# A change to a kernel

A Trainium2 kernel in Tile. Each change is traced through the code before it is run; then its result is given, and at the end why.

## The inputs

From the reference program:

~~~python
D_MODEL = 1024
BATCH = 1
SEQ = 256
DEPTH = 1
GRID_W = 64
CTX_LEN = 256
N_HEADS = 8
N_KV_HEADS = 2
Q_PER_KV = N_HEADS // N_KV_HEADS
HEAD_DIM = 64
ATTN_WIDTH = N_HEADS * HEAD_DIM
KV_WIDTH = N_KV_HEADS * HEAD_DIM
WINDOW = 128
ATTN_BLOCK = 128
SGU_HEADS = 8
SGU_HEAD_DIM = 64
SGU_WIDTH = SGU_HEADS * SGU_HEAD_DIM
SGU_CHUNK = 128
MIX_WIDTH = ATTN_WIDTH + SGU_WIDTH
KV_START = ATTN_WIDTH
KV_END = ATTN_WIDTH + 2 * KV_WIDTH
IN_WIDTH = KV_END + 2 * SGU_WIDTH
N_EXPERTS = 32
TOP_K = 4
D_FF_EXPERT = 1024
SWIGLU_LIMIT = 7.0
SWIGLU_ALPHA = 1.702
MOE_BLOCK = 256
ROPE_THETA = 10000.0
EPS = 1e-6
N_MOD = 6
kernel_name = "hybrid_swa_sgu_moe_dit_block"
_drawn_inputs = setup_inputs
def setup_inputs(seed: int = 0) -> dict:
    key = jax.random.key(seed)
    ks = jax.random.split(key, 27)
    f32 = jnp.float32
    def nrm(k, shape, scale):
        return jax.random.normal(k, shape, f32) * scale
    def gain(k, shape):
        return 1.0 + 0.02 * jax.random.normal(k, shape, f32)
    L = DEPTH
    return {
        "x": nrm(ks[0], (BATCH, SEQ, D_MODEL), 1.0),
        "c": nrm(ks[1], (BATCH, D_MODEL), 1.0),
        "ctx": nrm(ks[2], (BATCH, CTX_LEN, D_MODEL), 1.0),
        "c_ctx": nrm(ks[3], (D_MODEL,), 1.0),
        "w_ada": nrm(ks[4], (L, D_MODEL, N_MOD * D_MODEL), 0.5 * D_MODEL ** -0.5),
        "b_ada": nrm(ks[5], (L, N_MOD * D_MODEL), 0.02),
        "g_pre_mix": gain(ks[6], (L, D_MODEL)),
        "g_post_mix": gain(ks[7], (L, D_MODEL)),
        "g_pre_ffn": gain(ks[8], (L, D_MODEL)),
        "g_post_ffn": gain(ks[9], (L, D_MODEL)),
        "w_in": nrm(ks[10], (L, D_MODEL, IN_WIDTH), D_MODEL ** -0.5),
        "b_in": nrm(ks[11], (L, IN_WIDTH), 0.02),
        "attn_sink": nrm(ks[12], (L, N_HEADS), 0.5),
        "sgu_ln_g": gain(ks[13], (L, SGU_WIDTH)),
        "sgu_ln_b": nrm(ks[14], (L, SGU_WIDTH), 0.02),
        "sgu_w": nrm(ks[15], (L, SGU_HEADS, SGU_CHUNK, SGU_CHUNK), SGU_CHUNK ** -0.5),
        "sgu_b": gain(ks[16], (L, SGU_HEADS, SGU_CHUNK)),
        "g_attn_out": gain(ks[17], (L, ATTN_WIDTH)),
        "g_sgu_out": gain(ks[18], (L, SGU_WIDTH)),
        "w_out": nrm(ks[19], (L, MIX_WIDTH, D_MODEL), MIX_WIDTH ** -0.5),
        "b_out": nrm(ks[20], (L, D_MODEL), 0.02),
        "w_router": nrm(ks[21], (L, D_MODEL, N_EXPERTS), D_MODEL ** -0.5),
        "b_router": nrm(ks[22], (L, N_EXPERTS), 0.01),
        "w_gate_up": nrm(ks[23], (L, N_EXPERTS, D_MODEL, 2 * D_FF_EXPERT), D_MODEL ** -0.5),
        "b_gate_up": nrm(ks[24], (L, N_EXPERTS, 2 * D_FF_EXPERT), 0.02),
        "w_down": nrm(ks[25], (L, N_EXPERTS, D_FF_EXPERT, D_MODEL), D_FF_EXPERT ** -0.5),
        "b_down": nrm(ks[26], (L, N_EXPERTS, D_MODEL), 0.02),
    }
def setup_inputs(seed=0):
    import zlib
    import numpy as np
    out = dict(_drawn_inputs(seed))
    spreads = {}
    factors = {'g_pre_mix': 3.45,
     'g_post_mix': 3.133,
     'g_post_ffn': 8.0,
     'attn_sink': 8.0,
     'sgu_ln_g': 5.034,
     'sgu_ln_b': 4.182,
     'sgu_b': 8.0,
     'g_attn_out': 6.46,
     'g_sgu_out': 4.519,
     'b_out': 4.286,
     'b_router': 3.298,
     'b_gate_up': 8.0,
     'b_down': 8.0}
    for name, (base, spread) in spreads.items():
        noise = np.random.default_rng([zlib.crc32(name.encode()), seed]).standard_normal(out[name].shape)
        drawn = base * np.exp(spread * noise) if base else spread * noise
        out[name] = jnp.asarray(drawn.astype(out[name].dtype))
    for name, factor in factors.items():
        out[name] = (out[name] * factor).astype(out[name].dtype)
    return out
~~~

## The kernel

This version passes the check below. Parts that the changes do not touch are left out, as marked.

~~~python
# ... lines 1 to 4 stand in the diff
import concourse.tile as tile
from concourse import mybir
from concourse.bass_utils import run_bass_kernel_spmd
from concourse._compat import with_exitstack
F32 = mybir.dt.float32
BF16 = mybir.dt.bfloat16
FR = mybir.dt.float32r
I32 = mybir.dt.int32
AF = mybir.ActivationFunctionType
ALU = mybir.AluOpType
AX = mybir.AxisListType
ET = mybir.EngineType
P = 128
D = 1024
T = 256
KD = D // P
HEADS = 8
HD = 64
NE = 32
SL = 64
SM = 32
# ... lines 26 to 32 stand in the diff
C_ID, C_COS, C_SIN, C_IOTA, C_TRI, C_E96, C_W = 0, 128, 256, 384, 448, 576, 608
V_ADA, V_GPM, V_GPF, V_GQM, V_GQF, V_GA, V_GS, V_SB, V_C, V_CC, V_N = 0, 48, 56, 64, 72, 80, 84, 88, 96, 104, 112
R_BIN, R_LNG, R_LNB, R_BR, R_SINK, R_BOUT, R_N = 0, 1792, 2304, 2816, 2848, 2856, 3880
PLAN = """
first first bcast first@5 first first first split0 xin00@2 xin01@7 xin01 mod0@0 xin00 split0 xin10@3 first xin10
split0 mod0 mod0@7 split0 acc@6 bias mod0 bias bias bias bias bias split0 mod0 xin11@7 bias proj0 mod0 ada2 xin11
bias proj0 bias split0 bias bias bias bias bias bias bias split1 split1 proj0 split1 split0 split0 proj0 win1 mod1@7
split1 proj1 proj0 split2 mod1 split2 lctx split2 proj0 split1 split1 mod1@7 split2 mod1 mod1 split1 proj1 proj1
split3 mod2@7 split3 ada3 split2 split1 proj1 proj1 proj2 split2 mod2 split3 mod1 split3 cnorm mod2@7 proj2 proj3
split2 proj2 proj1 proj2 split3 win2 cnorm proj3 split2 split3 mod2 mod2 proj3 proj2 split3 split3 split4 proj3
proj3 proj3 cnorm mod3@7 split4 mod2 split4 proj2 split4 mod3 mod3@7 proj4 cnorm proj4 proj4 win3 cnorm split4 lws
split4 mod3 split4 split4 split5 split5 split5 split5 bparts proj4 cin01@7 bcast proj5 split5 split6 cin01 proj4
adb0 mod3 proj5 proj4 split6 split5 split5 proj5 cnorm split6 mod3 split7 split7 cin00@7 split6 split5 cin00 split7
split7 split6 proj5 proj6 lwr proj5 proj5 proj7 split6 split6 split7 proj7 cin10@7 cin00 split7 proj7 split7 cin00
cin10 proj6 cin01 split7 proj7 adb1 proj7 cin11@7 proj6 cin10 cin01 split6 proj7 cin11 oproj proj6 proj6 qrope0
proj6 ev_sv0 cin10 krope0 adb2 ev_sv1 cin11 kc0@7 gsv0 ev_su1 gsv1 qrope1 ev_su0 gsu1 cin11 qrope1 kc1 qrope0 kT00@2
kc1 kc0 oscore rest@1 q1@3 krope1 ckey1 gsv0 gsv0 kT01@4 ckey0 gsv1 q0@0 rest gsv0 kT10 ckey1 ckey0 q1 norm0 rest
kT20 adb3 kT11 q1 gsu1 kT30 q1 kT21 kT31 gsv1 q0 q0 key0 adc0 key1 rest rest gsu1 wsT1@7 oprobs gsu0 rest q0 key0
key1 rest norm0 rest gsv1 norm0 q0 ev_v gsu1 gsu0 sc002@0 q1 wsT1 sc001@2 norm1 sc002 wsT0@7 gsu0 sc003@4 braw sc001
sc011@6 norm0 sc000@3 sc003 wsT0 norm0 sc013@5 norm1 sc000 rest rest@1 soft00 soft00 soft00 sgu0@7 bparts sc011
soft00 soft00 rest gsu0 norm1 sgu0 sc010@1 rest@2 rest sc010 sc012@4 sc013 norm1 bparts sc012 soft01 sc100@7 soft00
soft01 adc1 rest@3 soft00 scale2@2 scale2 ring soft00 sgu0 soft01 soft00 norm1 soft00 wo1 soft01 soft01 soft00
pt003@0 sc102@4 sc101@1 rest bparts bparts pt003 sc102 pt000@5 pt000 pt002@3 sc100 sc103@6 sc101 sc103 pt001@0
pt000@5 soft01 bparts sgu0 pt003 soft01 pt002 scale2 bparts soft10 soft01 soft10 soft01 soft01 soft10 pt001 sgu1@2
pt002 soft01 soft10 rterms@3 bparts pt001 soft10 ring sgu1 bparts rterms pt010@4 pt011@7 sgu0@2 soft10 pt013@0
bparts sgu0 sc110@3 sc113@1 pt011 pt012@6 pt011 bparts sgu0 pt013 bparts soft10 soft10 pt013 bparts sgu0 rterms
sc112@7 pt012 pt010 w011@0 sc110 bparts sc111@2 bparts pt010 soft10 sc112 bparts sgu1 soft10 bparts pt012 sc113
sc111 w011 soft11 soft11 soft11 attn0 attn0 wo0 soft11 bparts w010@6 soft10 w010 bparts bparts soft11 soft11 w011
pt100@5 attn0@1 w010 soft11 attn0 pt100 scale2@2 w001@1 scale2 pt101@6 pt103@3 soft11 sgu1 pt103 pt100@0 sgu1@4 w001
pt103 pt101 pt102@2 attn0 pt101 soft11 w000@6 bparts sgu1 sgu1 pt102 soft11 soft11 pt110@7 pt110 w000 pt110 pt102
pt112@7 w001 w000 res0 sgu1 res0 pt113@3 pt113 w110@4 pt112 pt113 pt112 pt111@6 gate00 w111@7 gate01 pt111 res0 w111
ring res0 pt111 attn1 attn1 w110 res0 w110 res0 w111 res0 attn1@2 w100@5 w100 attn1 ring w101@3 w101 rx0@6 res0
rterms attn1 rx1@7 w100 res0 res1 rx0 w101 rx0@2 res1 res0 gate10 rx1 r01@7 ring res1 ring r00@1 rx1 r00 ring res1
gate11 late res1 ring ring r01 res1 gub1@3 ring r00@4 res1 r01 top0 res1 rm0@5 rm1@6 rm0 top0@4 res1 top0 rm0@7
gub0@5 hot0 rm1 res1 rm1 late top1 x1@4 x0@0 top1@2 top1 hot1 counts@2 bdn top0 x0 x1 top0 x0 x0 top1 x1 x0 x1 top0
x1 top1 x1 top1 x0 counts
"""
@with_exitstack
def kernel_body(
    ctx: ExitStack,
    tc: tile.TileContext,
    x: bass.AP,
    cx: bass.AP,
    vecs: bass.AP,
    rows: bass.AP,
    cst: bass.AP,
    w_ada: bass.AP,
    w_in: bass.AP,
    w_out: bass.AP,
    sgu_w: bass.AP,
    w_router: bass.AP,
    w_gate_up: bass.AP,
    b_gate_up: bass.AP,
    w_down: bass.AP,
    b_down: bass.AP,
    out: bass.AP,
):
    nc = tc.nc
    class InOrder:
        def __init__(self, engine):
            self.engine = engine
        def __getattr__(self, name):
            call = getattr(self.engine, name)
            def issue(*args, **kwargs):
# ... lines 97 to 102 stand in the diff
    ring = ctx.enter_context(tc.tile_pool(name="ring", bufs=1))
    keep = ctx.enter_context(tc.tile_pool(name="keep", bufs=1))
    psum = ctx.enter_context(tc.tile_pool(name="psum", bufs=1, space=bass.MemoryType.PSUM))
    serial = [0]
    def slot(i, name, dt=F32):
        return ring.tile([P, 4096], dt, tag=f"s{i}", name=name)
    def slot_halves(i, name, dt=F32):
        if i == SPLIT:
            return [ring.tile([P, 2048], dt, tag=f"s{i}{h}", name=f"{name}_{h}") for h in "ab"]
        w = slot(i, name, dt)
        return [w[:, 0:2048], w[:, 2048:4096], w]
    def bank(i, name="pb"):
        serial[0] += 1
        return psum.tile([P, 512], F32, tag=f"b{i}", name=f"{name}_{serial[0]}")
    def load(dst, src):
        SY.dma_start(out=dst, in_=src)
    def rsqrt_steps(pool, v, tag, bufs=1, eng=None):
        eng = eng or V
        serial[0] += 1
        w4 = pool.tile([P, 4], F32, tag=tag, name=f"{tag}_{serial[0]}", bufs=bufs)
        y, t, va, vb = (w4[:, i:i + 1] for i in range(4))
        def start():
            V.tensor_scalar(out=t.bitcast(I32), in0=v.bitcast(I32), scalar1=1, scalar2=None,
                            op0=ALU.arith_shift_right)
            V.tensor_scalar(out=y.bitcast(I32), in0=t.bitcast(I32), scalar1=-1, scalar2=MAGIC,
                            op0=ALU.mult, op1=ALU.add)
            eng.tensor_scalar(out=va, in0=v, scalar1=0.25, scalar2=None, op0=ALU.mult)
            eng.tensor_scalar(out=vb, in0=v, scalar1=0.0625, scalar2=None, op0=ALU.mult)
        def square(w):
            return lambda: eng.scalar_tensor_tensor(out=t, in0=y, scalar=w[:, 0:1], in1=y, op0=ALU.mult, op1=ALU.mult)
        def correct():
            eng.scalar_tensor_tensor(out=y, in0=t, scalar=-3.0, in1=y, op0=ALU.add, op1=ALU.mult)
        return y, [start] + [f for w in (v, va, vb) for f in (square(w), correct)]
    def bc(ap, shape):
        return ap.to_broadcast(shape)
    def stt(out, in0, scalar, in1, op0, op1, eng=None):
        (eng or V).scalar_tensor_tensor(out=out, in0=in0, scalar=scalar, in1=in1, op0=op0, op1=op1)
    def ts(out, in0, s1, s2=None, op0=ALU.mult, op1=ALU.add, eng=None):
        if s2 is None:
            (eng or V).tensor_scalar(out=out, in0=in0, scalar1=s1, scalar2=None, op0=op0)
        else:
            (eng or V).tensor_scalar(out=out, in0=in0, scalar1=s1, scalar2=s2, op0=op0, op1=op1)
    def tt(out, in0, in1, op, eng=None):
        (eng or V).tensor_tensor(out=out, in0=in0, in1=in1, op=op)
    MUL, ADD, SUB = ALU.mult, ALU.add, ALU.subtract
    pre_ctx = ExitStack()
    pre = pre_ctx.enter_context(tc.tile_pool(name="pre", bufs=1))
    def tmp(name, shape=None, dt=F32, bufs=3):
        serial[0] += 1
        return pre.tile(shape or [P, 512], dt, tag="tmp" if shape is None else name, name=f"{name}_{serial[0]}",
                        bufs=bufs)
    vrow = tmp("PT", [P, 512], bufs=2)[0:V_N, 0:P]
    load(vrow, vecs)
    xs = keep.tile([P, 2, D], F32, name="xs")
    for t in range(2):
        load(xs[:, t, :], x[P * t:P * t + P, :])
    cs = keep.tile([P, C_W], F32, name="cs")
    load(cs, cst)
    ident = cs[:, C_ID:C_ID + P]
    ada = []
    win = [None] * KD
    def load_ada(i):
        a = slot(i % 2, f"ada{i}").rearrange("p (k c) -> p k c", k=KD)
        src = w_ada.rearrange("(k p) c -> p k c", p=P)
        load(a[:, :, 0:256], src[:, :, 256 * i:256 * i + 256])
        load(a[:, :, 256:512], src[:, :, D + 256 * i:D + 256 * i + 256])
        ada.append(a)
# ... lines 170 to 214 left out
    tiles = {}
    def step(name, pieces):
        steps[name] = pieces
# ... lines 218 to 224 left out
        tiles[name] = bank(place[0], "acckx" if name == "kx" else "".join(map(str, name)))
        return tiles[name]
    def put(dst, src, eng=S):
        eng = place[1] or eng
        if eng is S:
# ... lines 230 to 234 left out
    def inverse_root(v, tag, factor, out=None):
# ... lines 236 to 243 left out
        for w in (v, va, vb):
            ts(t, y, w[:, 0:1], y[:, 0:1], MUL, MUL, eng=G)
            ts(y, t, -3.0, y[:, 0:1], ADD, MUL, eng=G)
        out = y if out is None else out
# ... lines 248 to 250 left out
    def first():
        G.memset(ones, 1.0)
        G.memset(sc, 0.0)
        G.memset(m4, 3.0e38)
        G.memset(browr[:, 0:3584].bitcast(F32), 0.0)
        yield
        for t in range(2):
            S.activation(xn[1][:, t, :], xs[:, t, :], AF.Square, accum_out=nsq[t])
        S.copy(brow0[:, 0, :], rowt[:, R_BIN:R_BIN + 1792])
        yield
        PE.transpose(psum_tile("vT")[:, 0:V_N], vrow, ident[0:V_N, 0:V_N])
        yield
        V.tensor_copy(out=onesr, in_=bc(ident[:, 0:1], [P, P]))
        zin = []
        for t in range(2):
            ts(nsq[t], nsq[t], 1.0 / D, EPS)
            zin.append(rsqrt_steps(pre, nsq[t], "rx", bufs=2))
            zin[t][1][0]()
        for a, b in zip(zin[0][1][1:], zin[1][1][1:]):
            a()
            b()
        V.tensor_copy(out=vT, in_=tiles["vT"][:, 0:V_N])
        yield
        S.activation(th16, vT[:, V_C:V_C + 16], AF.Tanh, scale=0.5)
        yield
        ts(xn[0][:, 0, :], xs[:, 0, :], zin[0][0][:, 0:1], -0.125, MUL, MUL)
        stt(th16, th16, 1.0, vT[:, V_C:V_C + 16], ADD, MUL)
        ts(sc[:, :, 0:2], th16.rearrange("p (r k) -> p k r", r=2), 0.5)
        ts(xn[0][:, 1, :], xs[:, 1, :], zin[1][0][:, 0:1], -0.125, MUL, MUL)
        yield
        tt(brow0[:, 1, :], rowt[:, R_BIN:R_BIN + 1792], brow0[:, 0, :].bitcast(F32), SUB)
    def broadcasts():
# ... lines 283 to 288 left out
        tt(seln, id4[:, 0, :], id4[:, 1, :], ADD, eng=G)
# ... lines 290 to 304 left out
    def modulation(i):
# ... lines 306 to 319 left out
        tt(m, pm2[:, 0:8].rearrange("p (g b r) -> p g b r", g=2, b=2), bc(bcol.unsqueeze(3), [P, 2, 2, 2]), ADD)
        a = pre.tile([P, 2, 2], F32, tag="a1", name=f"a1_{i}", bufs=4)
        gcol = vT[:, V_GPM + 2 * i:V_GPM + 2 * i + 2]
        stt(a, m[:, 1], 1.0, bc(gcol.unsqueeze(2), [P, 2, 2]), ADD, MUL)
        mT[i], a1[i] = m, a
        for k in (2 * i, 2 * i + 1):
            ts(hT[:, k, :], hT[:, k, :], a[:, k % 2, 0:1], m[:, 0, k % 2, 0:1], MUL, ADD)
        yield
        for k in (2 * i, 2 * i + 1):
            xsp[k] = tmp(("tmp", "PT")[i % 2], [P, 2, T], FR, bufs=3 - i % 2)
# ... lines 330 to 348 left out
        PE.matmul(out, lhsT=lhsT, rhs=rhs, start=n == 1, stop=n == total, skip_group_check=True)
# ... lines 350 to 370 left out
    def context_norm():
# ... lines 372 to 375 left out
        for t in range(2):
            ts(nsq[2 + t], nsq[2 + t], 1.0 / D, EPS)
            zs_.append((yield from inverse_root(nsq[2 + t], "rx", 1.0)))
        for t in range(2):
            yield
            z = zs_[t]
            if (place[1] or S) is S:
# ... lines 383 to 385 left out
    def context_in(t, q):
# ... lines 387 to 392 left out
        for j in range(4):
            k = 4 * q + j
            ts(cT[:, k, r], pb[:, P * j:P * j + P], a1[k // 2][:, k % 2, 1:2], mT[k // 2][:, 0, k % 2, 1:2], MUL, ADD)
# ... lines 396 to 413 left out
    def mod_columns(pt_, msb, i, fin):
# ... lines 415 to 417 left out
        tt(fin.rearrange("p (n c) -> p n c", n=2), pt_[:, 0:8].rearrange("p (c n) -> p n c", n=2),
           adav[:, 8 * i:8 * i + 8].rearrange("p (n c) -> p n c", n=2), ADD)
# ... lines 420 to 469 left out
    def load_chunk(e, j):
        if j < 4:
            return load_weights(e, 2, [(slice(0, 2048), w_gate_up[e, 256 * j:256 * j + 256, :])])
        return load_weights(e, 4, [(slice(0, D), w_down[e, 512 * (j - 4):512 * (j - 3), :])])
# ... lines 474 to 477 left out
    def load_gt2(j):
        gt2_parts.append(load_mod(5, j, slot(order[cursor[0] % NSLOT], f"adg{j}")))
        cursor[0] += 1
    todo = [(load_chunk, (e, j)) for e in range(NE) for j in range(6 if e < NE - 2 else 4)]
# ... lines 482 to 484 left out
    def load_more(n):
        for load_one, args in todo[loaded[0]:loaded[0] + n]:
            w = load_one(*args)
            if w is not None:
                chunks.setdefault(args[0], []).append(w)
        loaded[0] += n
    def load_ring():
        while True:
            load_more(1)
# ... lines 494 to 530 left out
    def key_rope(t):
# ... lines 532 to 536 left out
        tt(kdup(t).rearrange("p (v u d) -> p v u d", v=2, u=2), dup4(ta), dup4(tb), ADD)
# ... lines 538 to 551 left out
    def context_key(t):
        tt(tiles["kv"][:, 2 + t, :], tiles["acckc"][:, 256 * t:256 * t + 256], bkv, ADD)
# ... lines 554 to 566 left out
    def query_rope(t):
# ... lines 568 to 574 left out
        tt(q, q, heads4(tb), ADD)
# ... lines 576 to 593 left out
    def gelu(key, t):
# ... lines 595 to 603 left out
        stt(dst, a, 1.0, dst, ADD, MUL, eng=place[1])
    def sgu_norm(t):
# ... lines 606 to 612 left out
        z = yield from inverse_root(vv, "rl", 0.5)
# ... lines 614 to 618 left out
        tt(v, v, lnb, ADD, eng=place[1] or G)
# ... lines 620 to 627 left out
        PE.matmul(pb, lhsT=w, rhs=tiles["kh"][v], start=True, stop=False)
        PE.matmul(pb, lhsT=w, rhs=tiles["kl"][v], start=False, stop=False)
# ... lines 630 to 636 left out
    def soft(t, a):
# ... lines 638 to 640 left out
        stt(esk[:, t, c4], sink8[:, c4], 0.125, nm[:, t, c4], MUL, ADD)
# ... lines 642 to 649 left out
        tt(den[:, t, c4], den[:, t, c4], esk[:, t, c4], ADD)
        V.reciprocal(out=den[:, t, c4], in_=den[:, t, c4])
        for i in range(4):
# ... lines 653 to 655 left out
            if (place[1] or V) is S:
# ... lines 657 to 674 left out
    def attn_out(t):
# ... lines 676 to 688 left out
        za[t] = yield from inverse_root(v, "ra", 1.0)
    def sgu(t):
# ... lines 691 to 697 left out
        tt(m.rearrange("p (h d) -> p h d", h=HEADS), pb.rearrange("p (h d) -> p h d", h=HEADS),
           bc(vT[:, V_SB:V_SB + 8].unsqueeze(2), [P, HEADS, HD]), ADD)
# ... lines 700 to 710 left out
        zs[t] = yield from inverse_root(sv, "rs", 0.5)
# ... lines 712 to 715 left out
    def w_out_half(t, i, n):
# ... lines 717 to 722 left out
        if i == 1:
            stt(mixt[t][:, halves[n]], pb, zs[t][:, 0:1], bob[:, halves[n]], MUL, ADD)
        else:
            stt(mixt[t][:, halves[n]], pb, za[t][:, 0:1], mixt[t][:, halves[n]], MUL, ADD)
# ... lines 727 to 730 left out
    def rest_mod():
# ... lines 732 to 749 left out
        tt(fin.rearrange("p (j b) -> p j b", j=4), col, adav[:, 16:32].rearrange("p (j b) -> p j b", j=4), ADD)
# ... lines 751 to 763 left out
    def scale2():
# ... lines 765 to 776 left out
        stt(a2, fin, 1.0, vT[:, V_GPF:V_GPF + 8], ADD, MUL)
    def router_terms():
# ... lines 779 to 783 left out
        tt(row, pb[0:1, 0:NE], rsk[0:1, 0:NE], ADD)
# ... lines 785 to 806 left out
    def row_scale(sv, key, out=None):
        v = tmp(f"{key}v", [P, 1], bufs=2)
        stt(v, sv[:, 0:1], D * EPS, sv[:, 1:2], ADD, ADD)
        return (yield from inverse_root(v, f"r{key}", D ** 0.5, out))
    def residual(t):
# ... lines 812 to 815 left out
        z = tiles["zm", t] = yield from row_scale(sv, "m")
        sx = tmp("xms", [P, 2], bufs=2)
        for n, c in enumerate(halves):
            yield
            stt(xs[:, t, c], mixt[t][:, c], z[:, 0:1], xs[:, t, c], MUL, ADD)
# ... lines 821 to 824 left out
        yield from row_scale(sx, "x", zx[:, t:t + 1])
# ... lines 826 to 842 left out
    def late_logits():
        put(lx, tiles["lx"][:, 0:NE])
        yield
        stt(lx, tiles["lm"][:, 0:NE], tiles["zm", 1][:, 0:1], lx, MUL, ADD)
    def top4(t):
        lg = tmp("lg", [P, NE], bufs=2)
        stt(lg, lx if t else tiles["l0"][:, 0:NE], zx[:, t:t + 1], brt, MUL, ADD)
        m8 = tmp("m8", [P, 8], bufs=2)
        V.max(out=m8, in_=lg)
        V.tensor_copy(out=m4[:, 8 * t:8 * t + 4], in_=m8[:, 0:4])
        mr = tmp("mr", [P, NE], bufs=1)
        V.match_replace(out=mr, in_to_replace=m4[:, 8 * t:8 * t + 8], in_values=lg, imm_value=-3.0e38)
        V.tensor_scalar(out=mask[:, t, :], in0=mr, scalar1=-2.9e38, scalar2=None, op0=ALU.is_lt)
        yield
        pk = psum_tile("rank")
        PE.matmul(pk[:, 0:NE], lhsT=tri, rhs=mask[:, t, :], start=True, stop=t == 0)
        if t == 1:
            PE.matmul(pk[:, 0:NE], lhsT=bc(ones, [P, P]), rhs=mask[:, 0, :], start=False, stop=True)
        yield
        stt(pos1[:, t, :], pk[:, 0:NE], 1.0, mask[:, t, :], ADD, MUL)
        yield
        ng = tmp("ng", [P, 1], bufs=2)
        ts(ng, m8[:, 0:1], -1.0, eng=place[1])
        yield
        ex = tmp("ex", [P, NE], bufs=2)
        S.activation(ex, lg, AF.Exp, bias=ng[:, 0:1])
        yield
        tt(ex, ex, mask[:, t, :], MUL)
        sm = tmp("sm", [P, 1], bufs=2)
        V.tensor_reduce(out=sm, in_=ex, axis=AX.X, op=ADD)
        V.reciprocal(out=sm, in_=sm)
        ts(gate[:, t, :], ex, sm[:, 0:1])
    cnt = keep.tile([1, NE], I32, name="cnt")
    cmax = pre.tile([1, 1], F32, name="cmax")
    cmaxi = keep.tile([1, 1], I32, name="cmaxi")
    iota = cs[:, C_IOTA:C_IOTA + SL]
    oh0 = yacc[:, 0, 0:2 * P].rearrange("p (t s) -> p t s", t=2)
    xT0 = yacc[:, 1, :].rearrange("p (k s) -> p k s", k=KD)
    def first_one_hots(t):
        for j in range(2):
            ts(oh0[:, t, SL * j:SL * j + SL], iota, pos1[:, t, j:j + 1], zx[:, t:t + 1], ALU.is_equal, MUL)
        yield
    def first_rows(q):
        pb = psum_tile("accgx")
        for t in range(2):
            for j in range(4):
                k = 4 * q + j
                add_to(("gx", q), 8, pb[:, P * j:P * j + P], xs[:, t, P * k:P * k + P], oh0[:, t, :])
            yield
        for j in range(4):
            k = 4 * q + j
            src, a, b = pb[:, P * j:P * j + P], a2[:, k:k + 1], sh2[:, k:k + 1]
            if (place[1] or (V, S)[j // 2]) is S:
                S.activation(xT0[:, k, :], src, AF.Identity, scale=a, bias=b)
            else:
                ts(xT0[:, k, :], src, a, b)
            yield
    def gu_bias(e, b, pb):
        for c in range(2):
            f0 = 1024 * b + 512 * c
            PE.matmul(pb[64 * c:64 * c + 64, :], lhsT=bc(e96[0:96, e:e + 1], [96, 64]), rhs=bgu[0:96, f0:f0 + 512],
                      start=True, stop=False)
    def first_bias(b):
        gu_bias(0, b, psum_tile(("gu", b)))
        yield
    def load_bdown():
        tiles["bdn"] = keep.tile([P, D], F32, tag="gt2", name="bdn")
        load(tiles["bdn"][0:NE], b_down)
        yield
    def counts():
        pc = psum_tile("cnt")
        for t in range(2):
            PE.matmul(pc[0:1, 0:NE], lhsT=ones[:, 0:1], rhs=mask[:, t, :], start=t == 0, stop=t == 1)
# ... lines 916 to 922 stand in the diff
    step("bcast", broadcasts())
    for i in R4:
        step(f"mod{i}", modulation(i))
        step(f"adb{i}", load_rest(i, 1 + i))
        if i > 1:
            step(f"ada{i}", load_ada_win(load_ada, i))
        if i > 0:
            step(f"win{i}", load_ada_win(load_win, i))
    for k in range(KD):
        step(f"split{k}", split(k))
        step(f"proj{k}", projection(k))
    step("acc", open_sums())
    step("bias", bias_in())
    step("lctx", load_context())
    step("lws", load_ws())
    step("lwr", load_wr())
    step("cnorm", context_norm())
    step("ring", load_ring())
    step("braw", load_braw())
    step("bparts", bias_parts())
    step("wo0", load_wo(0, 2))
    step("wo1", load_wo(1, 0))
    step("oproj", open_proj())
    step("oscore", open_scores())
    step("oprobs", open_probs())
    step("rest", rest_mod())
    step("scale2", scale2())
    step("rterms", router_terms())
    step("late", late_logits())
    step("bdn", load_bdown())
    step("counts", counts())
    step("ev_v", evac("v", 0))
    for t in R2:
        for q in R2:
            step(f"xin{t}{q}", x_in(t, q))
            step(f"cin{t}{q}", context_in(t, q))
            step(f"kT{t}{q}", key_T(t, q))
            step(f"kT{2 + t}{q}", key_T(2 + t, q))
            step(f"soft{t}{q}", soft(t, q))
            step(f"gate{t}{q}", mix_gate(t, q))
            for i in R4:
                step(f"sc{t}{q}{i}", score(t, q, i))
                step(f"pt{t}{q}{i}", attend(t, q, i))
            for n in R2:
                step(f"w{t}{q}{n}", w_out_half(t, q, n))
        step(f"adc{t}", load_scale2(t, (1, 3)[t]))
        step(f"krope{t}", key_rope(t))
        step(f"qrope{t}", query_rope(t))
        step(f"q{t}", query_parts(t))
        step(f"kc{t}", context_kv(t))
        step(f"ckey{t}", context_key(t))
        step(f"key{t}", key_parts(t))
        step(f"wsT{t}", ws_T(t))
        step(f"norm{t}", sgu_norm(t))
        step(f"sgu{t}", sgu(t))
        step(f"attn{t}", attn_out(t))
        step(f"res{t}", residual(t))
        step(f"top{t}", top4(t))
        step(f"hot{t}", first_one_hots(t))
        step(f"x{t}", first_rows(t))
        step(f"gub{t}", first_bias(t))
        for key in ("su", "sv"):
            step(f"ev_{key}{t}", evac(key, t))
            step(f"g{key}{t}", gelu(key, t))
        for n in R2:
# ... lines 988 to 993 left out
    def mt(tag, shape, bufs=1, dt=F32):
        serial[0] += 1
        return moe.tile(shape, dt, tag=tag, name=f"{tag}_{serial[0]}", bufs=bufs)
    ohmT = cs[0:64, C_COS:C_COS + 2 * P].rearrange("p (t s) -> p t s", t=2)
    def modulate(xT, pb, k0, nk, w):
# ... lines 999 to 1001 left out
        tt(xT[:, k0:k0 + nk, :], xT[:, k0:k0 + nk, :], bc(sh2[:, k0:k0 + nk].unsqueeze(2), shp), ADD, eng=G)
    def one_hots(e, s0, oh, ohg):
        for t in range(2):
            if s0 == 0:
                if oh(t) is not None:
                    ts(oh(t), iota[:, 0:oh(t).shape[-1]], pos1[:, t, e:e + 1], zx[:, t:t + 1], ALU.is_equal, MUL)
                ts(ohg(t), iota[:, 0:ohg(t).shape[-1]], pos1[:, t, e:e + 1], gate[:, t, e:e + 1], ALU.is_equal, MUL)
            else:
                w = ohg(t).shape[-1]
                ts(oh(t), iota[:, 0:w], float(s0), pos1[:, t, e:e + 1], ADD, ALU.is_equal)
                ts(ohg(t), oh(t), gate[:, t, e:e + 1])
                ts(oh(t), oh(t), zx[:, t:t + 1])
    def pair_one_hots(p):
        oh = None if p == 0 else mt("oh", [P, 2, P])
        ohg = mt("ohg", [P, 2, P])
        for j in range(2):
            c = slice(SL * j, SL * j + SL)
            one_hots(2 * p + j, 0, lambda t: oh[:, t, c] if oh is not None else None, lambda t: ohg[:, t, c])
        return oh, ohg
    def gather_pair(oh):
        xT = mt("xT", [P, KD, P])
# ... lines 1023 to 1030 left out
    def slots_to_partitions(ohg):
# ... lines 1032 to 1035 left out
        ohT = mt("ohT", [P, 2, P])
        S.copy(ohT, po[:, 0:2 * P].rearrange("p (t s) -> p t s", t=2))
        yield ohT
    def gu_chunk(w, j, xT, s0, pgu):
        for i in range(2):
            k = 2 * j + i
            for b in range(2):
                for c in range(2):
                    f0 = 1024 * b + 512 * c
                    PE.matmul(pgu[b][64 * c:64 * c + 64, :], lhsT=xT[:, k, s0:s0 + SL], rhs=w[j][i][:, 0, f0:f0 + 512],
                              start=False, stop=k == KD - 1)
    def swiglu(pgu):
        g = mt("g", [P, 512])
        ts(g, pgu[0], 7.0, op0=ALU.min)
        sg = mt("sg", [P, 512])
        S.activation(sg, g, AF.Sigmoid, scale=1.702)
        u = mt("u", [P, 512])
        ts(u, pgu[1], 7.0, -7.0, ALU.min, ALU.max)
        stt(u, u, 1.0, g, ADD, MUL)
        tt(u, u, sg, MUL)
        return u
    def to_ff(u, aT=None):
        pa = bank(3, "aT")
        for q in range(4):
            PE.transpose(pa[:, P * q:P * q + P], u[:, P * q:P * q + P], ident)
        aT = mt("g", [P, 4, P]) if aT is None else aT
        S.copy(aT, pa.rearrange("p (q s) -> p q s", q=4))
        return aT
# ... lines 1064 to 1067 left out
    def down(w, aT, ye):
        py = bank(2, "py")
        for f in range(8):
            c, q = f // 4, f % 4
            for n in range(2):
                PE.matmul(py[64 * n:64 * n + 64, :], lhsT=aT[:, q, 64 * c:64 * c + 64], rhs=wd(w, f, 512 * n, 512),
# ... lines 1074 to 1076 left out
    def add_y(t, c, pb):
        tt(yacc[:, t, c], pb, yacc[:, t, c], ADD)
    def combine(ohT, ye, banks):
        pbs = []
        for i, c in enumerate(halves):
            for t in range(2):
                pb = bank(banks[2 * i + t], "cb")
                PE.matmul(pb, lhsT=ohT[:, t, :], rhs=ye[:, c], start=True, stop=True)
                pbs.append((t, c, pb))
        yield
        for t, c, pb in pbs:
            add_y(t, c, pb)
    more_aT = {}
    def more_start(e, s0, i, xT, pgu):
        ohs = mt("oh", [P, 2, 2, SM])
        oh, ohg = ohs[:, 0], ohs[:, 1]
        one_hots(e, s0, lambda t: oh[:, t, :], lambda t: ohg[:, t, :])
        pb = bank(4, "gx")
        for k in range(KD):
            for t in range(2):
                PE.matmul(pb[:, SM * k:SM * k + SM], lhsT=xs[:, t, P * k:P * k + P], rhs=oh[:, t, :],
                          start=t == 0, stop=t == 1)
        modulate(xT, pb, 0, KD, SM)
        po = bank(5, "ohT")
        for t in range(2):
            PE.transpose(po[0:SM, P * t:P * t + P], ohg[:, t, :], ident)
        S.copy(ohmT[SM * i:SM * i + SM], po[0:SM, 0:2 * P].rearrange("p (t s) -> p t s", t=2))
        for j in range(4):
            PE.matmul(pgu[SM * j:SM * j + SM, :], lhsT=bc(e96[0:96, e:e + 1], [96, SM]),
                      rhs=bgu[0:96, 512 * j:512 * j + 512], start=True, stop=False)
    def more_chunk(w, c, xT, pgu):
        for k in (2 * c, 2 * c + 1):
            for j in range(4):
                PE.matmul(pgu[SM * j:SM * j + SM, :], lhsT=xT[:, k, :], rhs=w[c][k % 2][:, 0, 512 * j:512 * j + 512],
                          start=False, stop=k == KD - 1)
    def more_end(i, pgu, b):
        g = mt("g", [P, 512])[0:64]
        ts(g, pgu[0:64], 7.0, op0=ALU.min)
        sg = mt("sg", [P, 512])[0:64]
        S.activation(sg, g, AF.Sigmoid, scale=1.702)
        tt(g, g, sg, MUL)
        ts(sg, pgu[64:128], 7.0, -7.0, ALU.min, ALU.max)
        stt(g, sg, 1.0, g, ADD, MUL)
        pa = bank(b, "aT")
        for q in range(4):
            PE.transpose(pa[:, 64 * q:64 * q + 64], g[:, P * q:P * q + P], ident[0:64, 0:64])
        S.copy(more_aT[i], pa[:, 0:256].rearrange("p (q s) -> p q s", q=4))
    def more_gu(e, s0, w, i):
        xT, pgu = mt("sg", [P, KD, SM]), bank(6, "pm")
        more_start(e, s0, i, xT, pgu)
        for c in range(4):
            more_chunk(w, c, xT, pgu)
        more_end(i, pgu, 7)
    def more_down(w, i):
        aT, r = more_aT[i], slice(SM * i, SM * i + SM)
        py = bank(2, "py")
        for f in range(8):
            c, q = f // 4, f % 4
            for n in range(4):
                PE.matmul(py[SM * n:SM * n + SM, 0:256], lhsT=aT[:, q, SM * c:SM * c + SM], rhs=wd(w, f, 256 * n, 256),
                          start=f == 0, stop=f == 7)
        yo = [mt("sg", [P, 512]), mt("u", [P, 512])]
        for n in range(4):
            src = py[SM * n:SM * n + SM, 0:256]
            dst = yo[n // 2][r, 256 * (n % 2):256 * (n % 2) + 256]
            if n % 2 == 0:
                S.copy(dst, src)
            else:
                V.tensor_copy(out=dst, in_=src)
        for n in range(2):
            for t in range(2):
# ... lines 1148 to 1158 stand in the diff
        G.memset(gT[64:128], 0.0)
        pb = bank(3, "gT")
        for t in range(2):
            PE.transpose(pb[0:NE, P * t:P * t + P], gate[:, t, :], ident)
        S.copy(gT[0:NE], pb[0:NE, 0:2 * P].rearrange("p (t s) -> p t s", t=2))
        yield
        for t in range(2):
            for n in range(2):
                pb = bank(6 + n, "yi")
                PE.matmul(pb, lhsT=gT[:, t, :], rhs=tiles["bdn"][:, halves[n]], start=True, stop=True)
                S.copy(yacc[:, t, halves[n]], pb)
    g2col = cs[:, C_TRI + 16:C_TRI + 24]
    def gate2():
        pm = bank(6, "mbg")
        for i in range(2):
            mod_half(pm, gt2_parts[i], i)
        msb = mt("u", [P, 512])
        S.copy(msb, pm)
        yield
        steps = mod_columns(bank(7, "modT"), msb, 5, g2col)
        next(steps)
        next(steps, None)
        stt(g2col, g2col, -0.125, vT[:, V_GQF:V_GQF + 8], MUL, MUL)
        tiles["gt2"] = keep.tile([P, D], F32, tag="gt2", name="gt2")
        yield
        for n in range(2):
            place[0] = 7 - n
            columns_to_row(g2col, n)
            S.copy(tiles["gt2"][:, halves[n]], tiles["gtb"])
            yield
    def project(c0, n, j, w, aT, ye, b):
        py, n = [bank(b + h, "py") for h in range(2)], n // 2
        for f in range(8):
            for h in range(2):
                PE.matmul(py[h][64 * h:64 * h + 64, 0:n], lhsT=aT[:, f % 4, 64 * (f // 4):64 * (f // 4) + 64],
                          rhs=wd(w, f, c0 + n * h, n), start=f == 0, stop=f == 7)
        yield
        rows = ye[SL * j:SL * j + SL]
        S.copy(rows[:, c0:c0 + n], py[0][0:64, 0:n])
        V.tensor_copy(out=rows[:, c0 + n:c0 + 2 * n], in_=py[1][64:128, 0:n])
        yield
    def add_up(c, i, ohT, ye, yg, b):
        for t in range(2):
            pb = bank(b + t, "cb")[:, 0:c.stop - c.start]
            PE.matmul(pb, lhsT=ohT[:, t, :], rhs=ye[:, c], start=True, stop=True)
            add_y(t, c, pb)
            S.activation(mt("sg", [P, 512])[:, 0:c.stop - c.start], yacc[:, t, c], AF.Square, scale=1 / 32,
                         accum_out=ysq[t][:, i:i + 1])
            tt(yg[:, t, c], yacc[:, t, c], tiles["gt2"][:, c], MUL, eng=G)
# ... lines 1208 to 1228 stand in the diff
        G.memset(ysq[t][:, 3:4], EPS)
    for b in (32, 64):
        G.memset(tiles["bdn"][b:2 * b], 0.0)
    xT, pgu = xT0, [tiles["gu", b] for b in range(2)]
    _, ohg = pair_one_hots(0)
    ye = ohT = None
    counts_of = {}
    def biases(e, b0):
        pgu = [bank(b0, "pg"), bank(b0 + 1, "pu")]
        for b in range(2):
            gu_bias(e, b, pgu[b])
        return pgu
    def turn(p, banks):
        turned = slots_to_partitions(ohg)
        next(turned)
        if p > 0:
            summed = combine(ohT, ye, banks)
            next(summed)
            next(summed, None)
        return next(turned), keep.tile([P, D], F32, tag="ye", name=f"ye{p}")
# ... lines 1249 to 1267 stand in the diff
        elif j == 1:
# ... lines 1269 to 1276 stand in the diff
                aT0 = to_ff(u0, scr[:, 0:512].rearrange("p (q s) -> p q s", q=4))
                ohT, ye = turn(p, (6, 7, 0, 1))
            if c == 2 and not last:
                counts_of[e + 1] = count(e + 1, counted)
        if e == NE - 2:
            scr = slot(order[cursor[0] % NSLOT], "scr")
            cursor[0] += 1
            w0, more0, cv0 = w, more, cv
            continue
        u = swiglu(pgu)
        if e == 1:
            bias = down_biases()
            next(bias)
        if j == 0:
            ohT, ye = turn(p, (4, 5, 6, 7))
        elif not last:
            xT = gather_pair(oh)
        if e == 1:
            next(bias, None)
        if last:
            first = project(0, 512, 0, w0, aT0, ye, 0)
            next(first)
# ... lines 1299 to 1313 stand in the diff
            next(g2)
            load_more(2)
    yg = scr[:, 1536:1536 + 2 * D].rearrange("p (t d) -> p t d", t=2)
    for step in (project(0, 256, 1, w, aT1, ye, 2), project(256, 256, 1, w, aT1, ye, 0), add_up(halves[0], 0, ohT, ye, yg, 4),
                 project(512, 512, 0, w0, aT0, ye, 2), project(512, 256, 1, w, aT1, ye, 0),
                 project(768, 256, 1, w, aT1, ye, 2), add_up(slice(512, 768), 1, ohT, ye, yg, 6),
                 add_up(slice(768, 1024), 2, ohT, ye, yg, 4)):
        for _ in step:
            pass
    zy = []
    for t in range(2):
        v = cs[:, C_TRI + 8 + t:C_TRI + 9 + t]
        V.tensor_reduce(out=v, in_=ysq[t], axis=AX.X, op=ADD)
        zy.append(rsqrt_steps(moe, v, f"ry{t}"))
    for a, b in zip(zy[0][1], zy[1][1]):
        a()
        b()
    for t in range(2):
        for c in halves:
            stt(xs[:, t, c], yg[:, t, c], zy[t][0][:, 0:1], xs[:, t, c], MUL, ADD)
            load(out[P * t:P * t + P, c], xs[:, t, c])
def shape_constants():
    t = np.arange(T)
    n_freq = HD // 4
    inv = (np.float32(10000.0) ** (-np.arange(n_freq, dtype=np.float32) / np.float32(n_freq))).astype(np.float32)
    ar = ((t // 64).astype(np.float32)[:, None] * inv).astype(np.float32)
    ac = ((t % 64).astype(np.float32)[:, None] * inv).astype(np.float32)
    cos = np.stack([np.cos(ar), np.cos(ar), np.cos(ac), np.cos(ac)], 1).reshape(T, 64)
    sin = np.stack([-np.sin(ar), np.sin(ar), -np.sin(ac), np.sin(ac)], 1).reshape(T, 64)
    c = np.zeros((P, C_W), np.float32)
    c[:, C_ID:C_ID + P] = np.eye(P)
    c[:, C_COS:C_COS + P] = cos.reshape(2, P, 64).transpose(1, 0, 2).reshape(P, P)
    c[:, C_SIN:C_SIN + P] = sin.reshape(2, P, 64).transpose(1, 0, 2).reshape(P, P)
    c[:, C_IOTA:C_IOTA + SL] = np.arange(1, SL + 1)
    c[:, C_TRI:C_TRI + P] = np.triu(np.ones((P, P)), 1)
    c[:, C_E96:C_E96 + NE] = np.arange(P)[:, None] % NE == np.arange(NE)
    return c
def kernel(x, c, ctx, c_ctx, w_ada, b_ada, g_pre_mix, g_post_mix, g_pre_ffn, g_post_ffn,
           w_in, b_in, attn_sink, sgu_ln_g, sgu_ln_b, sgu_w, sgu_b, g_attn_out, g_sgu_out,
           w_out, b_out, w_router, b_router, w_gate_up, b_gate_up, w_down, b_down):
    a = lambda v: np.ascontiguousarray(np.asarray(v))
    r = lambda v: a(v).reshape(-1, P)
    f = lambda v: a(v).reshape(-1)
    perm = lambda v: a(v).reshape((2, 4, HD) + np.shape(v)[1:]).swapaxes(0, 1).reshape(np.shape(v))
    wo = a(w_out)[0]
    vecs = np.concatenate([r(b_ada), r(g_pre_mix), r(g_pre_ffn), r(g_post_mix), r(g_post_ffn),
                           r(perm(f(g_attn_out))), r(g_sgu_out), r(sgu_b), r(c), r(c_ctx)], 0)
    rows = np.concatenate([f(b_in), f(sgu_ln_g), f(sgu_ln_b), f(b_router), f(attn_sink), f(b_out)])[None]
    ins = {
        "x": a(x)[0], "cx": a(ctx)[0], "vecs": vecs, "rows": rows,
        "cst": shape_constants(), "w_ada": a(w_ada)[0], "w_in": a(w_in)[0], "w_out": np.concatenate([perm(wo[0:512]), wo[512:]], 0),
        "sgu_w": a(sgu_w)[0], "w_router": a(w_router)[0], "w_gate_up": a(w_gate_up)[0],
        "b_gate_up": a(b_gate_up)[0], "w_down": a(w_down)[0], "b_down": a(b_down)[0],
    }
    nc = bacc.Bacc("TRN2", target_bir_lowering=False, num_devices=1)
    aps = {k: nc.dram_tensor(f"in_{k}_dram", v.shape, F32, kind="ExternalInput").ap() for k, v in ins.items()}
    o = nc.dram_tensor("out_0_dram", (T, D), F32, kind="ExternalOutput").ap()
    with tile.TileContext(nc) as tc:
        kernel_body(tc, **aps, out=o)
    res = run_bass_kernel_spmd(nc, [{f"in_{k}_dram": a(v) for k, v in ins.items()}], core_ids=[0])
    return res.results[0]["out_0_dram"].reshape(1, T, D)
~~~

## The check

Each version is built for the chip and then run in the instruction-level simulator with its race detector on. The run must end, and the outputs must be finite and agree with the reference within bounds. A version can fail by a data race, a semaphore race, a deadlock, NaN or inf, wrong values, a read of memory that it has not written, or a refusal by the build. The simulator fills memory that was never written with NaN and refuses most reads of bytes that still belong to an earlier tile. Tile gives a tile its slot at its first write; tiles of one tag take their slots in the order in which the code first writes them, while other ready work may be reordered; a deadlock over slots is found when the kernel is built.

## Change 1, to the kernel above

~~~diff
--- before.py
+++ after.py
@@ -1,4 +1,4 @@
-from contextlib import ExitStack
+from contextlib import ExitStack, nullcontext
 import numpy as np
 import concourse.bacc as bacc
 import concourse.bass as bass
@@ -26,7 +26,6 @@
 NSLOT = 10
 SPLIT = 6
 LATE = 1
-REST = 20
 EPS = 1e-6
 NEG = -1.0e30
 MAGIC = 0x5F3759DF
@@ -97,6 +96,7 @@
                 inst = call(*args, **kwargs)
                 if isinstance(inst, bass.BassInstruction):
                     tc.keep_in_program_order(inst)
+                    self.last = inst
                 return inst
             return issue
     V, S, G, PE, SY = (InOrder(e) for e in (nc.vector, nc.scalar, nc.gpsimd, nc.tensor, nc.sync))
@@ -916,7 +916,7 @@
         yield
         V.tensor_copy(out=cnt, in_=pc[0:1, 0:NE])
         V.tensor_reduce(out=cmax, in_=pc[0:1, 0:NE], axis=AX.X, op=ALU.max)
-        stt(cmax, pc[0:1, 0:1], float(SL), cmax, ADD, ALU.max)
+        stt(cmax, pc[0:1, 0:1], float(SM), cmax, ADD, ALU.max)
         V.tensor_copy(out=cmaxi, in_=cmax)
     R2, R4 = range(2), range(4)
     step("first", first())
@@ -1148,11 +1148,9 @@
                 pb = bank(6 + t, "cb")
                 PE.matmul(pb, lhsT=ohmT[r, t, :], rhs=yo[n][r, :], start=True, stop=True)
                 add_y(t, halves[n], pb)
-    def rows_left(cv, first, second):
+    def rows_left(cv, step):
         with tc.If(cv > SL):
-            first()
-            with tc.If(cv > SL + SM):
-                second()
+            step()
     def down_biases():
         gT = mt("sg", [P, 2, P])
         G.memset(gT[32:64], 0.0)
@@ -1208,21 +1206,24 @@
         yield
     ysq = [cs[:, C_TRI + 4 * t:C_TRI + 4 * t + 4] for t in range(2)]
     counted = [ET.PE, ET.DVE, ET.Activation, ET.Pool]
-    def count(e, engines=None):
-        return nc.values_load(cnt[0:1, e:e + 1], engines=engines, min_val=0, max_val=T)
-    def rest(cm):
-        more_aT[0] = mt("am0", [P, 4, 64])
+    def value(ap, engines, most):
+        with tc.issue_after(PE.last.ins) if engines is counted else nullcontext():
+            return nc.values_load(ap, engines=engines, min_val=0, max_val=most)
+    def count(e, engines=mybir.ALL_ENGINES):
+        return value(cnt[0:1, e:e + 1], engines, T)
+    def rest(cm, aT):
+        more_aT[0] = aT
         first = cursor[0]
-        with tc.If(cm > 2 * SL):
+        with tc.If(cm > SL + SM):
             for e in range(NE):
                 cv = count(e)
-                for b in range(SL if e < LATE else 2 * SL, T, SM):
+                for b in range(SL if e < LATE else SL + SM, T, SM):
                     with tc.If(cv > b):
                         cursor[0] = first
-                        w = [load_chunk(e, j) for j in range(5)]
+                        w = [load_chunk(e, j) for j in range(4)]
                         more_gu(e, b, w, 0)
                         cursor[0] = first
-                        w.append(load_chunk(e, 5))
+                        w += [load_chunk(e, j) for j in (4, 5)]
                         more_down(w, 0)
         cursor[0] = first
     for t in range(2):
@@ -1249,19 +1250,16 @@
     def down_rest(e, w, more, cv):
         if e >= LATE:
             more_aT.update(more)
-            rows_left(cv, lambda: more_down(w, 0), lambda: more_down(w, 1))
+            rows_left(cv, lambda: more_down(w, 0))
     for e in range(NE):
         p, j = e // 2, e % 2
         last = e == NE - 1
         w, more, cv = chunks[e], {}, None
         if e >= LATE:
             cv = counts_of.pop(e)
-            if last:
-                more = {i: scr[:, 1024 + 256 * i:1280 + 256 * i].rearrange("p (q s) -> p q s", q=4) for i in range(2)}
-            else:
-                more = {i: mt(f"am{i}", [P, 4, 64]) for i in range(2)}
+            more = {0: scr[:, 1024:1280].rearrange("p (q s) -> p q s", q=4) if last else mt("am0", [P, 4, 64])}
             more_aT.update(more)
-            rows_left(cv, lambda: more_gu(e, SL, w, 0), lambda: more_gu(e, SL + SM, w, 1))
+            rows_left(cv, lambda: more_gu(e, SL, w, 0))
         if last:
             u0 = swiglu(pgu)
             pgu = biases(e, 4)
@@ -1269,8 +1267,7 @@
             oh, ohg = pair_one_hots(p + 1)
         for c in range(4):
             gu_chunk(w, c, xT, SL * j, pgu)
-            if e != REST - 1 or c == 0:
-                load_more(1)
+            load_more(1)
             if e == 3:
                 next(g2, None)
             if c == 1 and last:
@@ -1299,15 +1296,13 @@
             aT1 = to_ff(u, scr[:, 512:1024].rearrange("p (q s) -> p q s", q=4))
             down_rest(e - 1, w0, more0, cv0)
             down_rest(e, w, more, cv)
+            rest(value(cmaxi[0:1, 0:1], mybir.ALL_ENGINES, T + SM), scr[:, 1280:1536].rearrange("p (q s) -> p q s", q=4))
             next(first)
             break
         aT = to_ff(u)
         pgu = biases(e + 1, 0)
         down_rest(e, w, more, cv)
         down(w, aT, ye[SL * j:SL * j + SL])
-        if e == REST - 1:
-            rest(nc.values_load(cmaxi[0:1, 0:1], min_val=0, max_val=T + SL))
-            load_more(3)
         load_more(2)
         if e == 2:
             g2 = gate2()
~~~

### Trace

1. Hunks in order.
 - The import adds `nullcontext`, and `REST` goes.
 - `InOrder.issue` stores `self.last`.
 - `counts()` seeds `cmax` with `SM` (32) instead of `SL` (64).
 - `rows_left` takes one step. The second block of 32 rows per expert goes, and with it tag `am1`, `ohmT[32:64]` and `more_aT[1]`.
 - `value` and `count` pass explicit engines, and wrap loads for `counted` in `tc.issue_after(PE.last.ins)`.
 - `rest` takes `aT`, tests `cm > SL + SM`, starts at 96 for e >= 1, and holds 4 chunks, then 2.
 - `down_rest` and the main loop use index 0 only.
 - The `REST - 1` exceptions on `load_more` go.
 - `rest` is called in the last expert, between the two `next(first)`, with `scr[:, 1280:1536]`.

2. Row coverage. The main path takes positions 1..64, and `more_gu(e, SL, w, 0)` takes 65..96. `rest` runs `range(96, 256, 32)` = 96, 128, ..., 224, the last block covering 225..256. Expert 0 has `e < LATE`, so it starts at 64. `one_hots` compares `iota[:, 0:32] + b` with `pos1`, so b=96 matches 97..128. No gap and no overlap.

3. Does the outer test still catch expert 0? `cmax = max(cnt0 + 32, max cnt)`, and `cm > 96` holds if cnt0 > 64 or some count > 96. The declared maximum `T + SM` = 288 equals 256 + 32. The instruction's operands are unchanged apart from the immediate.

4. Load counts. For old e=19 the loop loaded 1 at c=0, then 3, then 2, which is 6. New: 4 + 2 = 6. The `cursor[0] = first` at the end of `rest` restores the cursor as before, so slot assignment in the main loop is the same.

5. Do the slots that `rest` now overwrites hold live weights? The printed `todo` has 30*6 + 2*4 = 188 entries. Lines 482 to 484 are left out; the two `gt2` parts and the four down chunks of experts 30 and 31 must be loaded too, since `gate2` and `project` read them, giving 194. `PLAN` holds 9 `ring` tokens, and e=2 adds 2 extra. At the start of e=30, 9 + 2 + 180 = 191 are loaded, and c=0,1,2 finish the list. `scr` is therefore taken after all of them, as item 195. If the downs stand last, they are items 191..194, and 183..190 are the gate-up chunks of 30 and 31.

6. `rest` takes four successive positions, 196..199, which on ten slots are those of items 186..189: gate-up chunk 3 of expert 30 and chunks 0..2 of expert 31. Their last readers, `gu_chunk` and `more_gu`, precede `rest` in the code. The down chunks that the later `project` calls read (191..194) and `scr` (195) are five other slots. The down pair restarts at `first`, over chunks 0 and 1 that `more_gu` has just read; the new tiles wait for the release of the old ones. The old fifth simultaneous chunk would have been position 200, item 190; the new list does not need it.

7. `scr` columns: `aT0` 0:512, `aT1` 512:1024, `more` for expert 31 1024:1280, the new `aT` 1280:1536, `yg` 1536:3584. The view is [P, 4, 64] = 256 columns, which fits exactly. `more_end` writes it whole with `S.copy(more_aT[i], ...)` before `more_down` reads it.

8. PSUM at the new place. `project(0, 512, 0, w0, aT0, ye, 0)` has filled banks 0 and 1, which the second `next(first)` reads after `rest`. `more_start` uses 4 and 5, `pm` 6, `aT` 7, `more_down` 2, 6 and 7. None is 0 or 1. Banks 4 and 5 held `biases(e, 4)`, already consumed by `swiglu(pgu)`. Each bank use is a new tile, so Tile orders writer and earlier reader; the Trainium skill's PSUM page makes access by two engines to the same bank and quadrant at once an error, and no unordered pair appears.

9. SBUF tags. `g`, `u`, `sg` and `oh` are reused inside `rest`. The last main-path `u` was read by `to_ff` into `scr`, the last main-path `oh` by the final `gather_pair`, and `sg` is taken afresh by `add_up`. `ohT` and `ye` keep their own tags. The `ysq`, `v` and `g2col` cells lie in `C_TRI`, while `rest` reads `C_IOTA`, `C_ID` and writes `C_COS` onward: disjoint.

10. Are the sources still intact? `xs` is updated only after `rest`. `bgu` and `e96` are read by `biases(31, 4)` in the same iteration; `pos1`, `gate` and `zx` are read up to the final pair, and `a2` and `sh2` up to its gather. `yacc` receives `add_y` before `add_up` squares it, so the norm includes the `rest` rows.

11. `ohmT[0:32]`: expert 31's `more_gu` precedes `down_rest(e - 1, w0, ...)`, so with both experts above 64 rows expert 30's one-hots would be replaced. The removed code also used i=0 for both, so this diff does not bring it in; it matters only for such counts, against a mean of 256*4/32 = 32 rows. Whether these inputs give them cannot be read from the text, though the version before ran the same sequence on them.

12. `PE.last`: `issue` sets the attribute on the instance, so `__getattr__` is not consulted. Count loads come at c==2, right after `gu_chunk`, so the last instruction is a matmul outside any If. The edge only places the PE register load behind an earlier PE instruction, and likely closes no cycle here. The other engines get none. The loads inside `rest` pass `mybir.ALL_ENGINES`, so `engines is counted` is false and `nullcontext` applies. SP, which issues the loads in the If, is then among the engines. That this name exists is not shown.

13. Weighing. The riskiest new access is `rest` overwriting ring slots while both last experts' down chunks and `scr` are live. The cursor count closes it, with `w = [load_chunk(e, j) for j in range(4)]` keeping to dead gate-up slots. Banks 0 and 1 stay untouched. Remaining doubt lies in the hidden `todo` order and the builder names. The forecast is that the version passes.

Verdict before the run: it passes the check (chance of passing: 83 in 100).

### Result

The version passed the check. It also gave the right result on a Trainium2 chip.

## Why change 1 passed

A near version deadlocked:

~~~text
DeadlockException: Deadlock detected!
Tile we2_13_1868 (needed by I-1869, InstDMACopy from kernel.py::96) is waiting for a slot of tag 's3' of pool 'ring' (bufs=1); all of that tag's slots are held by we0_3_1556.
If the tiles on a line above must be live at the same time, raise bufs= for their tag or give some of them another tag.
  line 1367, in kernel: with tile.TileContext(nc) as tc:
~~~

From that version to this one:

~~~diff
--- before.py
+++ after.py
@@ -1,3 +1,3 @@
-from contextlib import ExitStack
+from contextlib import ExitStack, nullcontext
 import numpy as np
 import concourse.bacc as bacc
@@ -97,4 +97,5 @@
                 if isinstance(inst, bass.BassInstruction):
                     tc.keep_in_program_order(inst)
+                    self.last = inst
                 return inst
             return issue
@@ -1207,8 +1208,6 @@
     counted = [ET.PE, ET.DVE, ET.Activation, ET.Pool]
     def value(ap, engines, most):
-        loads, values = nc.values_load_multi_w_load_instructions(ap, engines=engines, min_val=0, max_val=most)
-        for inst in loads:
-            tc.keep_in_program_order(inst)
-        return values[0]
+        with tc.issue_after(PE.last.ins) if engines is counted else nullcontext():
+            return nc.values_load(ap, engines=engines, min_val=0, max_val=most)
     def count(e, engines=mybir.ALL_ENGINES):
         return value(cnt[0:1, e:e + 1], engines, T)
~~~

The place most likely to break is where the register loads for `tc.If` stand among the other instructions. The near version called `tc.keep_in_program_order(inst)` on every load from `values_load_multi_w_load_instructions`, for the four `counted` engines and for `mybir.ALL_ENGINES` alike. Its build stopped with `we2_13_1868`, needed by the DMA copy I-1869, waiting for tag `s3`, still held by `we0_3_1556`. That tag has `bufs=1`, so the newer tile needs the release of the older.

The only functional lines that differ are in `value`, so the pins on the loads brought the cycle. Likely a pinned load held back an instruction that the release of `we0_3_1556` needed; the message names no load, so the exact path is not shown.

This version pins no register load. `tc.issue_after(PE.last.ins)` adds edges on the tensor engine alone, from what the load traces there back to an instruction already traced; the loads on DVE, Activation and Pool get none, and `nullcontext()` leaves the `ALL_ENGINES` loads free. The deciding rule comes from the message (the slot is held) and the documented scope of `issue_after`.

The moved `rest` is sound too: it takes four ring positions whose gate-up readers precede it in the code, and banks 0 and 1 are outside its set.

The trace in hindsight. The forecast was right. Step 12 decided the scheduling question, noting that the edge points back to an earlier tensor instruction and that other engines get none; it did not foresee that pinning every load would deadlock. Step 5 is false: "`PLAN` holds 9 `ring` tokens"; it holds 10, so 192 items are loaded at the start of e=30 and c=0,1 finish the 194. `scr` is still item 195, so step 6 stands. Step 12's "right after `gu_chunk`" is inexact at e=3, where `next(g2, None)` stands between the two and `gate2` can supply the last tensor instruction; that instruction is still earlier and outside any If, so the conclusion holds. Steps 5 and 6 rested on the left-out tail of `todo` and a cyclic `order`. The pass settles that `mybir.ALL_ENGINES` exists. Step 11's reuse of `ohmT[0:32]` by experts 30 and 31 stands in both kernels; the pass does not show that both exceed 64 rows.

To carry over. When a change adds ordering to register loads that feed `tc.If` in a kernel with `bufs=1` ring slots, list which engines each new edge binds; an edge on one engine to an earlier instruction is far weaker than pinning the loads of every engine.
